# A change to a kernel

A Trainium2 kernel in raw Bass. Each change is traced through the code before it is run; then its result is given, and at the end why.

## The inputs

From the reference program:

~~~python
D_MODEL = 1024
BATCH = 1
SEQ = 1024
DEPTH = 1
N_META = 16
RWKV_HEADS = 8
HEAD_SIZE = 64
RWKV_WIDTH = RWKV_HEADS * HEAD_SIZE
CONV_GROUPS = 8
CONV_WIDTH = D_MODEL // 2
CONV_K = 3
DECAY_LORA = 64
AAA_LORA = 64
GATE_LORA = 128
N_EXPERTS = 32
TOP_K = 4
D_FF = D_MODEL
SWIGLU_ALPHA = 1.702
SWIGLU_LIMIT = 7.0
MOE_BLOCK = 128
NORM_EPS = 1e-5
LNX_EPS = 64e-5
IN_COLS = 3 * RWKV_WIDTH + 3 * CONV_WIDTH + 2 * D_MODEL
kernel_name = "hybrid_rwkv7_shortconv_moe_block"
_drawn_inputs = setup_inputs
def setup_inputs(seed: int = 0) -> dict:
    key = jax.random.key(seed)
    ks = iter(jax.random.split(key, 48))
    f32 = jnp.float32
    R, C, D = RWKV_WIDTH, CONV_WIDTH, D_MODEL
    def nrm(shape, scale):
        return scale * jax.random.normal(next(ks), shape, f32)
    def uni(shape):
        return jax.random.uniform(next(ks), shape, f32, 0.2, 0.8)
    n = jnp.arange(R, dtype=f32) / (R - 1)
    w0_base = (-6.5 + 5.0 * n ** 0.85)[None, :]
    return {
        "x": nrm((BATCH, SEQ, D), 1.0),
        "meta_tokens": nrm((N_META, D), 1.0),
        "ln1_g": 1.0 + nrm((DEPTH, D), 0.01),
        "w_in": nrm((DEPTH, D, IN_COLS), D ** -0.5),
        "mu_r": uni((DEPTH, R)),
        "mu_k": uni((DEPTH, R)),
        "mu_v": uni((DEPTH, R)),
        "mu_w": uni((DEPTH, D)),
        "mu_a": uni((DEPTH, D)),
        "mu_g": uni((DEPTH, D)),
        "w0": w0_base + nrm((DEPTH, R), 0.1),
        "w_w1": nrm((DEPTH, D, DECAY_LORA), D ** -0.5),
        "w_w2": nrm((DEPTH, DECAY_LORA, R), 0.1 * DECAY_LORA ** -0.5),
        "a0": nrm((DEPTH, R), 0.1),
        "w_a1": nrm((DEPTH, D, AAA_LORA), D ** -0.5),
        "w_a2": nrm((DEPTH, AAA_LORA, R), AAA_LORA ** -0.5),
        "w_g1": nrm((DEPTH, D, GATE_LORA), D ** -0.5),
        "w_g2": nrm((DEPTH, GATE_LORA, R), GATE_LORA ** -0.5),
        "k_k": 0.85 + nrm((DEPTH, R), 0.05),
        "k_a": 1.0 + nrm((DEPTH, R), 0.05),
        "r_k": nrm((DEPTH, R), 0.1),
        "lnx_g": 1.0 + nrm((DEPTH, R), 0.01),
        "lnx_b": nrm((DEPTH, R), 0.01),
        "w_o_rwkv": nrm((DEPTH, R, D), R ** -0.5),
        "conv_w": nrm((DEPTH, CONV_K, C), CONV_K ** -0.5),
        "w_o_conv": nrm((DEPTH, C, D), C ** -0.5),
        "w_o": nrm((DEPTH, D, D), D ** -0.5),
        "ln2_g": 1.0 + nrm((DEPTH, D), 0.01),
        "w_router": nrm((DEPTH, D, N_EXPERTS), D ** -0.5),
        "b_router": nrm((DEPTH, N_EXPERTS), 0.01),
        "w_e_gate": nrm((DEPTH, N_EXPERTS, D, D_FF), D ** -0.5),
        "b_e_gate": nrm((DEPTH, N_EXPERTS, D_FF), 0.01),
        "w_e_up": nrm((DEPTH, N_EXPERTS, D, D_FF), D ** -0.5),
        "b_e_up": nrm((DEPTH, N_EXPERTS, D_FF), 0.01),
        "w_e_down": nrm((DEPTH, N_EXPERTS, D_FF, D), D_FF ** -0.5),
        "b_e_down": nrm((DEPTH, N_EXPERTS, D), 0.01),
        "lnf_g": 1.0 + nrm((D,), 0.01),
    }
def setup_inputs(seed=0):
    import zlib
    import numpy as np
    out = dict(_drawn_inputs(seed))
    spreads = {}
    factors = {'mu_w': 8.0,
     'w_w1': 6.143,
     'w_w2': 4.264,
     'lnx_g': 13.944,
     'lnx_b': 13.353,
     'b_e_gate': 23.103,
     'b_e_up': 29.151,
     'b_e_down': 53.166,
     'lnf_g': 154.469,
     'ln2_g': 3.18,
     'b_router': 2.936}
    for name, (base, spread) in spreads.items():
        noise = np.random.default_rng([zlib.crc32(name.encode()), seed]).standard_normal(out[name].shape)
        drawn = base * np.exp(spread * noise) if base else spread * noise
        out[name] = jnp.asarray(drawn.astype(out[name].dtype))
    for name, factor in factors.items():
        out[name] = (out[name] * factor).astype(out[name].dtype)
    return out
~~~

## The kernel

This version passes the check below. Parts that the changes do not touch are left out, as marked.

~~~python
from contextlib import ExitStack
import concourse.bass as bass
from concourse import mybir
class Plan:
    def __init__(self, nc, at):
        self.nc, self.at = nc, at
    def __call__(self, name, shape, dt=mybir.dt.float32):
        size = 4
        for n in shape[1:]:
            size *= n
        t = self.nc.alloc_sbuf_tensor_at(name, shape, dt, offset=self.at)
        self.at += (size + 31) // 32 * 32
        return t[(slice(None),) * len(shape)]
def mixing_program(nc, ctx, a, bank, keep, shared):
    f32 = mybir.dt.float32
    f32r = mybir.dt.float32r
    u32 = mybir.dt.uint32
    ALU = mybir.AluOpType
    ACT = mybir.ActivationFunctionType
    AX = mybir.AxisListType
    D = 1024
    META = 16
    TOK = 1040
    NT = 10
    TP = TOK // NT
    KT = D // 128
    RW = 512
    NJ = RW // 128
    HS = 64
    NCH = 4
    CH = TOK // NCH
    NU = 2 * NT
    NB = NU // 4
    LEVELS = 7
    EPS = 1e-5
    LNX_EPS = 64e-5
    DECAY = 0.6065306597126334
    def sem(name):
        return ctx.enter_context(nc.semaphore(name))
# ... lines 40 to 43 left out
    START = shared['start']
    wk = Plan(nc, START)
    AT = wk("AT", [TP, NU, 4, TP])
# ... lines 47 to 52 left out
    X = wk("X", [TP, NU, 128])
# ... lines 54 to 56 left out
    S = wk("S", [128, NT + 1, HS])
    U = wk("U", [TP, NU, HS])
# ... lines 59 to 131 left out
    shared.update(mT=mT, wo_t=wo_t, after_wo=wk.at + 4 * KT * D)
    VEC = {}
# ... lines 134 to 139 left out
    JV = {name: i for i, name in enumerate(('mu_r', 'mu_k', 'mu_v', 'w0', 'a0', 'k_k', 'k_a', 'r_k', 'lnx_g', 'lnx_b'))}
    def pj(name):
        return vj[:, JV[name]:JV[name] + 1]
    TA = 'bkav'
    PE_J = ([('z', c) for c in range(NCH)] + [('p', 'r', 0), ('p', 'r', 1)] + [('n', c) for c in range(NCH)]
# ... lines 145 to 157 left out
    ACT_J = ([('p', 'k', c) for c in range(NCH)] + [(x, c) for c in range(NCH) for x in 'za'] + ['sq', ('p', 'r', 0), ('p', 'r', 1)]
# ... lines 159 to 162 left out
    DVE_J = (['k_d', 'k', 'kkr'] + [('cs', c) for c in range(NT)]
# ... lines 164 to 174 left out
    POOL_J = ['vj', 'w2', 'wg2', 'T0', 'R0']
    class Order:
        def __init__(self, sem, labels):
            self.sem, self.labels, self.next = sem, {x: i for i, x in enumerate(labels)}, 0
            assert len(self.labels) == len(labels)
        def done(self, eng, label, j, passed=None):
            eng.wait_ge(self.sem, j * len(self.labels) + self.labels[label] + 1)
            if passed is not None:
                eng.sem_inc(passed, 1)
        def mark(self, ins, label):
            assert self.labels[label] == self.next, label
            self.next = (self.next + 1) % len(self.labels)
            ins.then_inc(self.sem, 1)
# ... lines 188 to 232 left out
    def cols(w, c0, n=128):
        return w[:, bass.ds(c0, n)].rearrange("(k p) c -> p k c", p=128)
    def x_tile(t):
        if t == 0:
            return [((0, META), a['meta_tokens']), ((META, TP), a['x'][0:TP - META, :])]
        return [((0, TP), a['x'][TP * t - META:TP * (t + 1) - META, :])]
# ... lines 239 to 257 left out
        def load(i, c0):
            sp.dma_start(ring[:, i, :, :], cols(w_in, c0)).then_inc(ring_in[i], 16)
# ... lines 260 to 278 left out
        def load_gate(d, into, arrived, i):
            if i < 2:
                sp.dma_start(into[:, i, :, :], cols(w_in, d * 128 + 6 * RW + D * i)).then_inc(arrived[i], 16)
            else:
                sp.dma_start(into[:, 2, 0:4, :], cols(a['w_o_rwkv'], d * 128)).then_inc(arrived[2], 16)
                sp.dma_start(into[:, 2, 4:8, :], cols(a['w_o_conv'], d * 128)).then_inc(arrived[2], 16)
        def load_gates(d, into, arrived):
            for i in range(3):
                load_gate(d, into, arrived, i)
# ... lines 288 to 307 left out
        def step(ins):
            n[0] += 1
            ins.then_inc(pool_c, 1)
            pool.wait_ge(pool_c, n[0])
        def select(out, op, base, pattern, cm, fill):
            step(nc.gpsimd.affine_select(out=out, in_=out, compare_op=op, fill=fill, base=base, pattern=pattern,
                                         channel_multiplier=cm))
# ... lines 315 to 346 left out
    def evac_groups():
        return ((0, 4), (4, 8), (8, 10))
    def on_scalar(act):
        for t in range(NT):
# ... lines 351 to 358 left out
            if t == 1:
                act.wait_ge(vec_ps, 1)
                nc.scalar.activation(vec[:, :], bank[7][:, 0:84], ACT.Copy).then_inc(vec_done, 1)
        for m in range(2):
            for c in range(NCH):
                act.wait_ge(lora_ps, 4 * m + c + 1)
                nc.scalar.activation(o1[:, m, CH * c:CH * (c + 1)], bank[c % 2][:, 0:CH], ACT.Copy).then_inc(lora_ev, 1)
                nc.scalar.activation(o2[:, m, 1 + CH * c:1 + CH * (c + 1)], bank[2 + c % 2][:, 0:CH], ACT.Copy).then_inc(lora_ev, 1)
        act.wait_ge(lora_mix, 4)
        nc.scalar.activation(lw[0:64, :], o1[0:64, 0, :], ACT.Tanh).then_inc(lora_done, 1)
        nc.scalar.activation(lw[64:128, :], o1[64:128, 0, :], ACT.Copy).then_inc(lora_done, 1)
        nc.scalar.activation(lg[:, :], o1[:, 1, :], ACT.Sigmoid).then_inc(lora_done, 1)
        with act.Fori(0, NJ) as j:
            act.wait_ge(col_free, j + 1)
            pool_j.done(act, 'vj', j)
            def project_out(x, c, bk):
                act_j.mark(nc.scalar.activation(pb[:, 'rkv'.index(x), 2 + CH * c:2 + CH * (c + 1)], bank[bk][:, 0:CH], ACT.Copy),
                           ('p', x, c))
# ... lines 377 to 438 left out
        def tokens_hi(c):
            nc.scalar.activation(xm_hi[:, :, CH * c:CH * (c + 1)], xnT[:, :, CH * c:CH * (c + 1)], ACT.Copy
                                 ).then_inc(xm_hi_done, 1)
        def weights_hi(i, arrived):
            act.wait_ge(ring_in[i], arrived)
            nc.scalar.activation(ring_hi[:, i, :, :], ring[:, i, :, :], ACT.Copy).then_inc(ring_hi_done, 1)
        def weights2_hi(i, arrived):
            act.wait_ge(ring2_in[i], arrived)
            nc.scalar.activation(ring2_hi[i][:, :, :], ring2[:, i, :, :], ACT.Copy).then_inc(ring2_hi_done, 1)
        act.wait_ge(col_free, NJ + 1)
        tokens_hi(0)
# ... lines 450 to 481 left out
        def xnT_copy(t):
            dve.wait_ge(xnT_ps, t + 1)
            for h in range(2):
                nc.vector.tensor_tensor(xnT[:, 4 * h:4 * h + 4, TP * t:TP * (t + 1)],
                                        bank[2 * (t % 2) + h][:, 0:4 * TP].rearrange("p (k t) -> p k t", k=4),
                                        vec[:, VEC['ln1_g'] + 4 * h:VEC['ln1_g'] + 4 * h + 4].unsqueeze(2).to_broadcast(
                                            [128, 4, TP]), ALU.mult).then_inc(xnT_done, 1)
# ... lines 489 to 519 left out
        def tt(label, out, a_, b_, op):
            dve_j.mark(nc.vector.tensor_tensor(out, a_, b_, op), label)
        def stt(label, out, in0, s, in1, op0, op1):
            dve_j.mark(nc.vector.scalar_tensor_tensor(out=out, in0=in0, scalar=s, in1=in1, op0=op0, op1=op1), label)
        def chunks(x):
            return x.rearrange("p (c t) -> p c t", t=TP)
# ... lines 526 to 528 left out
            def shift_mix(x, dst):
                i = 'rkv'.index(x)
                act_j.done(dve, ('p', x, NCH - 1), j)
                tt(x + '_d', dst[:, :], pb[:, i, 1:TOK + 1], pb[:, i, 2:TOK + 2], ALU.subtract)
                dve_j.done(dve, x + '_d', j)
                stt(x, dst[:, :], dst[:, :], pj('mu_' + x), pb[:, i, 2:TOK + 2], ALU.mult, ALU.add)
# ... lines 535 to 608 left out
            dve_j.mark(nc.vector.tensor_copy(S[:, 1, :], np_[:, 0, :]), ('S', 0))
# ... lines 610 to 642 left out
        def tokens_lo(c):
            dve.wait_ge(xm_hi_done, c + 1)
            t = slice(CH * c, CH * (c + 1))
            nc.vector.tensor_tensor(xm_lo[:, :, t], xnT[:, :, t], xm_hi[:, :, t].bitcast(f32), ALU.subtract
                                    ).then_inc(xm_lo_done, 1)
        def weights_lo(i, n):
            dve.wait_ge(ring_hi_done, n)
            nc.vector.tensor_tensor(ring_lo[:, i, :, :], ring[:, i, :, :], ring_hi[:, i, :, :].bitcast(f32), ALU.subtract
                                    ).then_inc(ring_lo_done, 1)
        def weights2_lo(i, n):
            dve.wait_ge(ring2_hi_done, n)
            nc.vector.tensor_tensor(ring2_lo[:, i, :, :], ring2[:, i, :, :], ring2_hi[i][:, :, :].bitcast(f32), ALU.subtract
                                    ).then_inc(ring2_lo_done, 1)
# ... lines 656 to 701 left out
    def on_tensor(pe):
# ... lines 703 to 715 left out
        for m in range(2):
            for c in range(NCH):
# ... lines 718 to 723 left out
                ins.then_inc(lora_ps, 1)
        def mm(ps, lhsT, rhs, start=True, stop=True):
            return nc.tensor.matmul(ps, lhsT, rhs, start=start, stop=stop)
        def hp(h):
            return slice(HS * h, HS * (h + 1))
        def tp(c):
            return slice(TP * c, TP * (c + 1))
        def project_keys():
            for c in range(NCH):
                for k in range(KT):
                    ins = mm(bank[2 + c][:, 0:CH], ring[:, 1, k, :], xnT[:, k, CH * c:CH * (c + 1)], k == 0, k == KT - 1)
                ins.then_inc(k_ps, 1)
# ... lines 736 to 889 left out
        def three(ps, w_hi, w_lo, t, start, stop):
            mm(ps, w_hi, xm_hi[:, t[0], t[1]], start, False)
            mm(ps, w_hi, xm_lo[:, t[0], t[1]], False, False)
            return mm(ps, w_lo, xm_hi[:, t[0], t[1]], False, stop)
# ... lines 894 to 935 left out
def experts_program(nc, ctx, a, bank, shared, out):
# ... lines 937 to 939 left out
    ALU = mybir.AluOpType
    ACT = mybir.ActivationFunctionType
    AX = mybir.AxisListType
    D = 1024
    META = 16
    TOK = 1040
    NT = 10
    TP = TOK // NT
    KT = D // 128
    E = 32
    TOPK = 4
    LIMIT = 7.0
    ALPHA = 1.702
    EPS = 1e-5
    ROWS = 128
    OV = 32
    WIDE = ROWS + OV
    MAXR = shared['rounds']
    MAXB = shared['blocks']
    HK, HC = 4, 512
    NPIECE = 12
    NRING = 4
    NRAW = 6
    LEAD = 3
    NGOT = 5
# ... lines 965 to 968 left out
    def sem(name):
        return ctx.enter_context(nc.semaphore(name))
    gate_ps, up_ps, y_ps, ov_ps, tx_ps, ta_ps = bank[0], bank[1], bank[2:4], bank[4:6], bank[6], bank[7]
# ... lines 972 to 1004 left out
    before = rt("before", [TP, NT + 1, E])
# ... lines 1006 to 1034 left out
    def raw_piece(j):
        s = j % NRAW
        return raw_first[:, s, :, :] if s < 4 else raw_rest[:, s - 4, :, :]
# ... lines 1038 to 1043 left out
    x_ov = ex("x_ov", [128, KT, OV])
# ... lines 1045 to 1052 left out
    a_ov = ex("a_ov", [128, KT, OV])
    y_rows = ex("y_rows", [ROWS, D])
    yo_rows = ex("yo_rows", [128, 2, 128])
# ... lines 1056 to 1088 left out
    bias_lo_done = sem("bias_lo_done")
    bias_out = sem("bias_out")
    kind_done = sem("kind_done")
    def sems(name, n):
        return [sem(f"{name}{i}") for i in range(n)]
    raw_in = sems("raw_in", NRAW)
    hi_done = sem("hi_done")
    lo_done = sem("lo_done")
    piece_used = sem("piece_used")
    bias_got = sem("bias_got")
    gu_read = sems("gu_read", 2)
    sig_done = sems("sig_done", 2)
    glu_mid = sems("glu_mid", 2)
    glu_done = sems("glu_done", 2)
    aT_ps = sems("aT_ps", 2)
    ahi_done = sem("ahi_done")
    alo_done = sem("alo_done")
    aov_done = sem("aov_done")
    y_read = sems("y_read", 2)
    pe_passed = sem("pe_passed_e")
    idx_in = sems("idx_in", 2)
# ... lines 1110 to 1126 left out
    X_WIDE = (7, 8, 9, 10)
    LAST_COUNTS = (TOK - 1) // ROWS
    def x_bank(f, wide):
        return ov_ps[0] if f == 1 and not wide else tx_ps
    def piece_of(j):
        if j < 8:
            return (w_gate, w_up)[j // 2 % 2], j % 2, j // 4
        return w_down, (j - 8) // 2, j % 2
    def on_sync(sp):
# ... lines 1136 to 1148 left out
                sp.dma_start(bias_rows_d[:, :, 1, :], bias_lo.bitcast(f32)).then_inc(bias_out, 16)
        sp.wait_ge(table_done, 1)
        n_wide = sp.value_load(starts[0:1, MAXR + 1:MAXR + 2], min_val=1, max_val=E)
        rounds = sp.value_load(table[0:1, MAXR + 1:MAXR + 2], min_val=2, max_val=MAXR - 1)
        sp.wait_ge(hn_out[0], 16 * (NT // 2))
        sp.wait_ge(hn_out[1], 16 * (NT // 2))
        sp.wait_ge(bias_out, 32)
        def load(e_reg, n, j, wide):
            if wide:
                sp.wait_ge(piece_used, n + 1 - NRAW + NRING)
            else:
                sp.wait_ge(lo_done, n + 1 - NRAW + NRING)
            sp.sem_inc(sp_passed, 1)
            load_now(e_reg, j)
        def load_now(e_reg, j):
            w, kh, ch = piece_of(j)
            sp.dma_start(raw_piece(j).rearrange("p k c -> p (k c)"),
                         w[bass.ds(e_reg, 1), kh, ch, :, :].rearrange("a p c -> (a p) c")).then_inc(raw_in[j % NRAW], 16)
        e0 = sp.value_load(table[0:1, 0:1], min_val=0, max_val=E - 1)
        sp.wait_ge(lo_done, NRING)
        for j in range(NRAW):
            load_now(e0, j)
        for first, last, wide in ((0, n_wide, True), (n_wide, rounds, False)):
            with sp.Fori(first, last) as r:
                e = sp.value_load(table[0:1, bass.ds(r, 1)], min_val=0, max_val=E - 1)
                e_next = sp.value_load(table[0:1, bass.ds(r + 1, 1)], min_val=0, max_val=E - 1)
                for j in range(NRAW, NPIECE + NRAW):
                    load(e if j < NPIECE else e_next, r * NPIECE + j, j % NPIECE, wide)
        sp.wait_ge(piece_used, rounds * NPIECE + NRING)
        sp.sem_inc(sp_passed, 1)
        sp.dma_start(gf_b, lnf_g.partition_broadcast(TP)).then_inc(gf_in, 16)
        for t in range(NT):
            sp.wait_ge(fin_done, t + 1)
            if t == 0:
                sp.dma_start(out[0:TP - META, :], fin[META:TP, 0, :]).then_inc(out_done[0], 16)
            else:
                sp.dma_start(out[TP * t - META:TP * (t + 1) - META, :], fin[:, t % 2, :]).then_inc(out_done[t % 2], 16)
        sp.wait_ge(out_done[0], 16 * (NT // 2))
        sp.wait_ge(out_done[1], 16 * (NT // 2))
    def on_gpsimd(pool):
# ... lines 1189 to 1194 left out
        nc.gpsimd.iota(iota_e, pattern=[[1, E]], base=0, channel_multiplier=0,
                       allow_small_or_imprecise_dtypes=True).then_inc(pool_const, 1)
        nc.gpsimd.iota(iota_q, pattern=[[1, MAXR + 1]], base=0, channel_multiplier=0,
                       allow_small_or_imprecise_dtypes=True).then_inc(pool_const, 1)
        nc.gpsimd.memset(kind_f, 1.0).then_inc(pool_const, 1)
        pool.wait_ge(pool_const, 6)
# ... lines 1201 to 1224 left out
        def gather(r, wide):
            start = pool.value_load(starts[0:1, bass.ds(r, 1)], min_val=0, max_val=(MAXB - 2) * ROWS)
            pool.dma_start(idx_t[:, 0:1], rowtok_d[bass.ds(start, ROWS), :]).then_inc(idx_in[0], 16)
            if wide:
                pool.dma_start(idx_t[0:OV, 1:2], rowtok_d[bass.ds(start + ROWS, OV), :]).then_inc(idx_in[1], 16)
            pool.wait_ge(idx_in[0], r * 16 + 16)
            pool.sem_inc(pool_passed, 1)
            nc.gpsimd.indirect_dma_start(out=x_rows, out_offset=None, in_=hn_d,
                                         in_offset=bass.IndirectOffsetOnAxis(ap=idx_t[:, 0:1], axis=0)).then_inc(rows_in[0], 16)
            if wide:
                pool.wait_ge(idx_in[1], r * 16 + 16)
                pool.sem_inc(pool_passed, 1)
                nc.gpsimd.indirect_dma_start(out=xo_rows[0:OV, :], out_offset=None, in_=hn_d,
                                             in_offset=bass.IndirectOffsetOnAxis(ap=idx_t[0:OV, 1:2], axis=0)
                                             ).then_inc(rows_in[1], 16)
        def get_biases(r):
            e = pool.value_load(table[0:1, bass.ds(r, 1)], min_val=0, max_val=E - 1)
            pool.dma_start(bias_t[0:6, :], bias_d[bass.ds(e, 1), :, :].rearrange("a n c -> (a n) c")).then_inc(bias_got, 16)
        gather(0, True)
        get_biases(0)
        for first, last, wide in ((0, n_wide, True), (n_wide, rounds, False)):
            with pool.Fori(first, last) as r:
                pool.wait_ge(rows_in[0], r * 16 + 16)
                if wide:
                    pool.wait_ge(rows_in[1], r * 16 + 16)
                pool.wait_ge(xT_ps[3 if wide else 1], r + 1)
                gather(r + 1, wide)
                pool.wait_ge(piece_used, r * NPIECE + 10 + NRING)
                pool.sem_inc(pool_passed, 1)
                get_biases(r + 1)
        pool.wait_ge(y_out[0], rounds * 16 + 16)
        pool.wait_ge(y_out[1], n_wide * 64 + 64)
        pool.wait_ge(bias_got, rounds * 16 + 16)
        pool.wait_ge(lo_done, rounds * NPIECE + NRING + LEAD)
        for s in range(LEAD, NRAW):
            pool.wait_ge(raw_in[s], rounds * 16 * (NPIECE // NRAW) + 16)
        pool.wait_ge(hi_done, rounds * NPIECE + NRING)
        pool.sem_inc(pool_passed, 1)
        for t in range(NT):
# ... lines 1264 to 1270 left out
    def on_scalar(act):
        for t in range(NT + 1):
            if t == 3:
                act.wait_ge(bias_in, 48)
                nc.scalar.activation(bias_hi, bias_rows, ACT.Copy).then_inc(bias_hi_done, 1)
                act.wait_ge(pool_const, 8)
                nc.scalar.activation(kind_row, kind_f, ACT.Copy).then_inc(kind_done, 1)
                nc.scalar.activation(kind_ov, kind_f[:, :, 0:OV], ACT.Copy).then_inc(kind_done, 1)
            if t >= 1:
                u = t - 1
# ... lines 1281 to 1283 left out
                for h in range(2):
                    nc.scalar.activation(hnT[:, u % 2, 4 * h:4 * h + 4, :],
                                         bank[4 + h][:, 0:4 * TP].rearrange("p (k t) -> p k t", k=4),
                                         ACT.Copy).then_inc(hnT_done, 1)
            if t < NT:
                act.wait_ge(wo_add, 2 * (t + 1))
# ... lines 1290 to 1300 left out
        def split_hi(n, use, j):
            act.wait_ge(raw_in[j % NRAW], use)
            act.wait_ge(piece_used, n + 1)
            nc.scalar.activation(w_hi[:, j % NRING, :, :], raw_piece(j), ACT.Copy).then_inc(hi_done, 1)
        def x_hi_part(r, f, wide):
            act.wait_ge(xT_ps[f], r + 1)
            tx = x_bank(f, wide)[:, :].rearrange("p (k s) -> p k s", k=4)
            if f < 2:
                nc.scalar.activation(x_hi[:, 4 * f:4 * f + 4, :], tx, ACT.Copy).then_inc(xhi_done[f], 1)
            else:
                nc.scalar.activation(x_ov[:, 4 * (f - 2):4 * (f - 2) + 4, :], tx[:, :, 0:OV], ACT.Copy).then_inc(xov_done[f - 2], 1)
        def a_hi_part(r, h):
            act.wait_ge(aT_ps[0], r * 2 + h + 2)
            nc.scalar.activation(a_hi[:, 4 * h:4 * h + 4, :], ta_ps[:, :].rearrange("p (k s) -> p k s", k=4),
                                 ACT.Copy).then_inc(ahi_done, 1)
        def a_ov_part(r, h):
            act.wait_ge(aT_ps[1], r * 2 + h + 2)
            nc.scalar.activation(a_ov[:, 4 * h:4 * h + 4, :], ta_ps[:, 0:128].rearrange("p (c s) -> p c s", c=4),
                                 ACT.Copy).then_inc(aov_done, 1)
        for j in range(NRING):
            split_hi(j, 16, j)
        for f in range(4):
            x_hi_part(0, f, True)
        for first, last, wide in ((0, n_wide, True), (n_wide, rounds, False)):
            with act.Fori(first, last) as r:
                for j in range(NPIECE):
                    jn = j + NRING
                    if j == 8:
                        a_hi_part(r, 1)
                        if wide:
                            x_hi_part(r + 1, 1, wide)
                    split_hi(r * NPIECE + jn, r * (16 * NPIECE // NRAW) + 16 * (jn // NRAW) + 16, jn % NPIECE)
                    if j in (10, 11):
                        n = j - 10
                        if j == 10:
                            act.wait_ge(y_out[0], r * 16 + 16)
                            if wide:
                                act.wait_ge(y_out[1], r * 64 + 64)
                        act.wait_ge(piece_used, r * NPIECE + j + 1 + NRING)
                        nc.scalar.activation(y_rows[:, HC * n:HC * (n + 1)], y_ps[n][:, :], ACT.Copy).then_inc(y_read[0], 1)
                        if wide:
                            nc.scalar.activation(yo_rows[:, n, :], ov_ps[n][:, 0:128], ACT.Copy).then_inc(y_read[1], 1)
                    if j in (1, 5):
                        h = j // 4
                        act.wait_ge(gu_read[0], r * 4 + 2 * h + 3)
                        act.wait_ge(glu_done[0], r * 2 + h + 1)
                        nc.scalar.activation(s_t, g_t, ACT.Sigmoid, scale=ALPHA).then_inc(sig_done[0], 1)
                        if wide:
                            act.wait_ge(gu_read[1], r * 4 + 2 * h + 3)
                            act.wait_ge(glu_done[1], r * 2 + h + 1)
                            nc.scalar.activation(s_ov, g_ov, ACT.Sigmoid, scale=ALPHA).then_inc(sig_done[1], 1)
                    if j == 4 and wide:
                        a_hi_part(r, 0)
                    if j == 5:
                        if wide:
                            a_ov_part(r, 0)
                        else:
                            a_hi_part(r, 0)
                    if j == 7:
                        for f in range(1 if wide else 2):
                            x_hi_part(r + 1, f, wide)
                    if wide:
                        if j == 9:
                            a_ov_part(r, 1)
                        if j in (9, 10):
                            x_hi_part(r + 1, X_WIDE.index(j), wide)
                act.wait_ge(y_read[0], r * 2 + 4)
                start = act.value_load(starts[0:1, bass.ds(r, 1)], min_val=0, max_val=(MAXB - 2) * ROWS)
                act.dma_start(ys_d[bass.ds(start, ROWS), :], y_rows).then_inc(y_out[0], 16)
                if wide:
                    act.wait_ge(y_read[1], r * 2 + 4)
                    for c in range(4):
                        act.dma_start(ys_d[bass.ds(start + ROWS, OV), :].rearrange("t (n c x) -> c t n x", n=2, c=4)[c],
                                      yo_rows[OV * c:OV * (c + 1), :, :]).then_inc(y_out[1], 16)
        for t in range(NT):
            act.wait_ge(sum_done, TOPK * (t + 1))
# ... lines 1377 to 1382 left out
    def on_vector(dve):
        steps = [0]
        def link(ins):
            steps[0] += 1
            ins.then_inc(route, 1)
            dve.wait_ge(route, steps[0])
# ... lines 1389 to 1393 left out
        def choose(u):
            dve.wait_ge(logit_ps, u + 1)
            nc.vector.tensor_tensor(lg[:, u % 2, :], bank[6 + u % 2][0:TP, 0:E], br_b, ALU.add).then_inc(lg_read, 1)
            dve.wait_ge(lg_read, u + 1)
            link(nc.vector.max(top_v[:, u, :], lg[:, u % 2, :]))
            nc.vector.max_index(top_i[:, u, :], top_v[:, u, :], lg[:, u % 2, :]).then_inc(top_done, 1)
        for t in range(NT):
            if t % 2 == 0:
                dve.wait_ge(h_in[t // 2], 48 if t == 0 else 32)
            for n in range(2):
                dve.wait_ge(wo_ps, 2 * t + n + 1)
# ... lines 1405 to 1499 left out
        def split_lo(n, j):
            dve.wait_ge(hi_done, n + 1)
            nc.vector.tensor_tensor(w_lo[:, j % NRING, :, :], raw_piece(j),
                                    w_hi[:, j % NRING, :, :].bitcast(f32), ALU.subtract).then_inc(lo_done, 1)
        def x_lo_part(r, f, wide):
            dve.wait_ge(xhi_done[f], r + 1)
            part = (slice(None), slice(4 * f, 4 * f + 4), slice(None))
            nc.vector.tensor_tensor(x_lo[part], x_bank(f, wide)[:, :].rearrange("p (k s) -> p k s", k=4), x_hi[part].bitcast(f32),
                                    ALU.subtract).then_inc(xlo_done[f], 1)
        def a_lo_part(r, h):
            dve.wait_ge(ahi_done, r * 2 + h + 1)
            part = (slice(None), slice(4 * h, 4 * h + 4), slice(None))
            nc.vector.tensor_tensor(a_lo[part], ta_ps[:, :].rearrange("p (k s) -> p k s", k=4), a_hi[part].bitcast(f32),
                                    ALU.subtract).then_inc(alo_done, 1)
        for j in range(LEAD):
            split_lo(j, j)
        for f in range(2):
            x_lo_part(0, f, True)
        for first, last, wide in ((0, n_wide, True), (n_wide, rounds, False)):
            main = (gate_ps[:, :], up_ps[:, :], g_t, s_t, u_t)
            over_ = (ov_ps[0][:, 0:128], ov_ps[1][:, 0:128], g_ov, s_ov, u_ov)
            tiles = (main, over_) if wide else (main,)
            with dve.Fori(first, last) as r:
                for j in range(NPIECE):
                    h = j // 4
                    if j in (1, 5):
                        dve.wait_ge(piece_used, r * NPIECE + j + 1 + NRING)
                        for t, (gp, up, g, s, u) in enumerate(tiles):
                            nc.vector.tensor_scalar(g, gp, LIMIT, None, ALU.min).then_inc(gu_read[t], 1)
                    if j in (3, 7):
                        dve.wait_ge(piece_used, r * NPIECE + j + 1 + NRING)
                        for t, (gp, up, g, s, u) in enumerate(tiles):
                            dve.wait_ge(aT_ps[t], r * 2 + h + 1)
                            nc.vector.tensor_scalar(u, up, LIMIT, -LIMIT, ALU.min, ALU.max).then_inc(gu_read[t], 1)
                        for t, (gp, up, g, s, u) in enumerate(tiles):
                            dve.wait_ge(gu_read[t], r * 4 + 2 * h + 4)
                            nc.vector.scalar_tensor_tensor(out=u, in0=u, scalar=1.0, in1=g, op0=ALU.add, op1=ALU.mult
                                                           ).then_inc(glu_mid[t], 1)
                        for t, (gp, up, g, s, u) in enumerate(tiles):
                            dve.wait_ge(glu_mid[t], r * 2 + h + 1)
                            dve.wait_ge(sig_done[t], r * 2 + h + 1)
                            nc.vector.tensor_tensor(u, u, s, ALU.mult).then_inc(glu_done[t], 1)
                    if j == 6 and not wide:
                        a_lo_part(r, 0)
                    if j == 7 and wide:
                        x_lo_part(r + 1, 0, wide)
                    if j == 8:
                        a_lo_part(r, 1)
                    if j == (8 if wide else 9):
                        x_lo_part(r + 1, 1, wide)
                    split_lo(r * NPIECE + j + LEAD, (j + LEAD) % NPIECE)
                    if j == 4 and wide:
                        a_lo_part(r, 0)
                    if j == 8 and not wide:
                        x_lo_part(r + 1, 0, wide)
        dve.wait_ge(gf_in, 16)
        def finish(t):
            dve.wait_ge(fstd_done, t + 1)
            nc.vector.reciprocal(frs[:, t:t + 1], frs[:, t:t + 1]).then_inc(frs_done, 1)
            dve.wait_ge(frs_done, t + 1)
            if t >= 2:
                dve.wait_ge(out_done[t % 2], 16 * (t // 2))
            nc.vector.scalar_tensor_tensor(out=fin[:, t % 2, :], in0=h_all[:, t, :], scalar=frs[:, t:t + 1], in1=gf_b,
                                           op0=ALU.mult, op1=ALU.mult).then_inc(fin_done, 1)
# ... lines 1564 to 1574 left out
    def on_tensor(pe):
        def project_out(t, n):
            if t == 0:
                pe.wait_ge(wo_in[n], 16)
            if t >= 2:
                pe.wait_ge(wo_add, 2 * (t - 2) + n + 1)
            for k in range(KT):
                ins = nc.tensor.matmul(bank[2 * (t % 2) + n][0:TP, :], mT[:, k, TP * t:TP * (t + 1)],
                                       wo_t[:, k, 512 * n:512 * (n + 1)], start=k == 0, stop=k == KT - 1)
            ins.then_inc(wo_ps, 1)
# ... lines 1585 to 1613 left out
        nc.tensor.matmul(bank[0][0:TP, 0:NT * E], ones[:, 0:TP], before[:, 0:NT, :].rearrange("p t e -> p (t e)"),
                         start=False, stop=True).then_inc(rank_ps, 1)
        nc.tensor.matmul(bank[1][0:TP, 0:E], ones[:, 0:TP], before[:, NT, :], start=True, stop=True).then_inc(rank_ps, 1)
        pe.wait_ge(table_done, 1)
        n_wide = pe.value_load(starts[0:1, MAXR + 1:MAXR + 2], min_val=1, max_val=E)
        rounds = pe.value_load(table[0:1, MAXR + 1:MAXR + 2], min_val=2, max_val=MAXR - 1)
        pe.wait_ge(kind_done, 1)
        def x_part(r, f, wide):
            pe.wait_ge(rows_in[f // 2], r * 16 + 16)
            if wide and f in (1, 2):
                pe.wait_ge(xlo_done[f - 1], r + 1)
            if f == 3:
                pe.wait_ge(xov_done[0], r + 1)
            for k in range(4):
                c = (4 * (f % 2) + k) * 128
                ins = nc.tensor.transpose(x_bank(f, wide)[:, k * 128:(k + 1) * 128], (x_rows, xo_rows)[f // 2][:, c:c + 128], ident[:, :])
            ins.then_inc(xT_ps[f], 1)
        def a_part(r, h, wide):
            pe.wait_ge(glu_done[0], r * 2 + h + 2)
            pe.wait_ge(alo_done, r * 2 + h + 1)
            if wide:
                pe.wait_ge(aov_done, r * 2 + h + 1)
            for k in range(4):
                ins = nc.tensor.transpose(ta_ps[:, k * 128:(k + 1) * 128], u_t[:, k * 128:(k + 1) * 128], ident[:, :])
            ins.then_inc(aT_ps[0], 1)
        def a_ov_part(r, h):
            pe.wait_ge(glu_done[1], r * 2 + h + 2)
            pe.wait_ge(alo_done, r * 2 + h + 2)
            nc.tensor.transpose(ta_ps[:, 0:128], u_ov, ident[:, :]).then_inc(aT_ps[1], 1)
        def products(ps, m_hi, m_lo, slot, k0, start, stop):
            for k in range(HK):
                hi, lo = m_hi[:, k0 + k, :], m_lo[:, k0 + k, :]
                nc.tensor.matmul(ps[:, :], hi, w_hi[:, slot, k, :], start=start and k == 0, stop=False)
                nc.tensor.matmul(ps[:, :], hi, w_lo[:, slot, k, :], start=False, stop=False)
                ins = nc.tensor.matmul(ps[:, :], lo, w_hi[:, slot, k, :], start=False, stop=stop and k == HK - 1)
            return ins
        def ov_products(ps, m, j, k0, start, stop):
            for k in range(HK):
                for c in range(4):
                    ins = nc.tensor.matmul(ps[OV * c:OV * (c + 1), 0:128], m[:, k0 + k, :], raw_piece(j)[:, k, 128 * c:128 * (c + 1)],
                                           start=start and k == 0, stop=stop and k == HK - 1)
            return ins
        def ov_bias(ps, kind, c0, start, stop):
            for c in range(4):
                ins = nc.tensor.matmul(ps[OV * c:OV * (c + 1), 0:128], kind_ov[:, kind, :],
                                       bias_t[:, c0 + 128 * c:c0 + 128 * (c + 1)].bitcast(f32), start=start, stop=stop)
            return ins
        for f in range(4):
            x_part(0, f, True)
        for first, last, wide in ((0, n_wide, True), (n_wide, rounds, False)):
            with pe.Fori(first, last) as r:
                for j in range(8):
                    g, h = j // 2, j // 4
                    ps = (gate_ps, up_ps)[g % 2]
                    pe.wait_ge(lo_done, r * NPIECE + j + 1 + NRING)
                    if j == 0:
                        for f in range(2):
                            pe.wait_ge(xlo_done[f], r + 1)
                    if j % 2 == 0:
                        pe.wait_ge(gu_read[0], r * 4 + g + 1)
                    ins = products(ps, x_hi, x_lo, j % NRING, HK * (j % 2), j % 2 == 0, False)
                    if j == 1:
                        pe.wait_ge(bias_got, r * 16 + 16)
                    if j % 2 == 1:
                        ins = nc.tensor.matmul(ps[:, :], kind_row[:, g % 2, :], bias_t[:, HC * h:HC * (h + 1)],
                                               start=False, stop=True)
                    if wide:
                        if j == 0:
                            for f in range(2):
                                pe.wait_ge(xov_done[f], r + 1)
                        if j in (0, 2):
                            pe.wait_ge(y_read[1], r * 2 + 1 + j // 2)
                        if j % 2 == 0:
                            pe.wait_ge(gu_read[1], r * 4 + g + 1)
                        ins = ov_products(ov_ps[g % 2], x_ov, j, HK * (j % 2), j % 2 == 0, False)
                        if j % 2 == 1:
                            ins = ov_bias(ov_ps[g % 2], g % 2, HC * h, False, True)
                    ins.then_inc(piece_used, 1)
                    if j == 4 and wide:
                        a_part(r, 0, wide)
                    if j == 5:
                        if wide:
                            a_ov_part(r, 0)
                        else:
                            a_part(r, 0, wide)
                for j in range(8, NPIECE):
                    n, k0 = j % 2, HK * ((j - 8) // 2)
                    if j == 9:
                        a_part(r, 1, wide)
                    if wide:
                        x_part(r + 1, X_WIDE.index(j - 1), wide)
                    elif j == 8:
                        for f in range(2):
                            x_part(r + 1, f, wide)
                    pe.wait_ge(lo_done, r * NPIECE + j + 1 + NRING)
                    pe.wait_ge(alo_done, r * 2 + 2 + (j - 8) // 2)
                    if j < 10:
                        pe.wait_ge(y_read[0], r * 2 + 1 + n)
                        nc.tensor.matmul(y_ps[n][:, :], kind_row[:, 2, :], bias_t[:, HC * n:HC * (n + 1)],
                                         start=True, stop=False)
                    ins = products(y_ps[n], a_hi, a_lo, j % NRING, k0, False, j >= 10)
                    if wide:
                        if j == 10:
                            a_ov_part(r, 1)
                        pe.wait_ge(aov_done, r * 2 + 2 + (j - 8) // 2)
                        if j < 10:
                            pe.wait_ge(gu_read[1], r * 4 + 5 + n)
                            ov_bias(ov_ps[n], 2, HC * n, True, False)
                        ins = ov_products(ov_ps[n], a_ov, j, k0, False, j >= 10)
                    ins.then_inc(piece_used, 1)
            if wide:
                pe.wait_ge(aov_done, n_wide * 2 + 1)
                pe.wait_ge(y_read[1], n_wide * 2 + 2)
                for f in range(2):
                    pe.wait_ge(xov_done[f], n_wide + 1)
                pe.sem_inc(pe_passed, 1)
    return on_sync, on_gpsimd, on_scalar, on_vector, on_tensor
def program(nc, a, out):
    f32 = mybir.dt.float32
    u32 = mybir.dt.uint32
    TOK, D, E, TOPK, ROWS = 1040, 1024, 32, 4, 128
    TP, NT = 104, 10
    MINB = TOK * TOPK // ROWS
    MAXB = (TOK * TOPK + E * (ROWS - 1)) // ROWS + 4
    MAXR = (TOK * TOPK + E * (ROWS - 1)) // ROWS + 2
    with ExitStack() as ctx:
        bank = [ctx.enter_context(nc.psum_tensor(f"bank{i}", [128, 512], f32)) for i in range(8)]
        hn_d = nc.dram_tensor("hn_d", (TOK, D), f32).ap()
        ys_d = nc.dram_tensor("ys_d", (MAXB * ROWS, D), f32).ap()
        rowtok_d = nc.dram_tensor("rowtok_d", (MAXB * ROWS, 1), u32).ap()
        bias_d = nc.dram_tensor("bias_d", (E, 6, D), f32).ap()
        keep = Plan(nc, (nc.sbuf_base + 63) // 64 * 64)
        shared = dict(ident=keep("ident", [128, 128]), eps_t=keep("eps_t", [128, 1]))
        shared.update(gates=keep("gates", [TP, NT, TOPK]), dest=keep("dest", [TP, NT * TOPK], u32))
# ... lines 1748 to 1751 left out
        shared['zero_out'] = ctx.enter_context(nc.semaphore("zero_out"))
        for name in ("wo_add", "gate_mul"):
            shared[name] = ctx.enter_context(nc.semaphore(name))
        shared["h_in"] = [ctx.enter_context(nc.semaphore(f"h_in{n}")) for n in range(NT // 2)]
        shared["wo_in"] = [ctx.enter_context(nc.semaphore(f"wo_in{n}")) for n in range(2)]
        ys_rest = [ys_d[b * ROWS:(b + 2) * ROWS, :].rearrange("(p b) d -> p (b d)", b=2) for b in range(MINB, MAXB, 2)]
        shared.update(hn_d=hn_d, ys_d=ys_d, rowtok_d=rowtok_d, bias_d=bias_d, blocks=MAXB, rounds=MAXR, ys_rest=ys_rest,
                      rowtok_rows=rowtok_d.rearrange("(q s) a -> q (s a)", s=ROWS), zeroed=16 * (1 + len(ys_rest)))
# ... lines 1760 to 1764 left out
        def _(sp):
            for part in (mixing, experts):
                part[0](sp)
        @block.gpsimd
        def _(pool):
            for part in (mixing, experts):
                part[1](pool)
        @block.scalar
        def _(act):
            for part in (mixing, experts):
                part[2](act)
        @block.vector
        def _(dve):
            for part in (mixing, experts):
                part[3](dve)
        @block.tensor
        def _(pe):
            for part in (mixing, experts):
                part[4](pe)
_INS = ['x', 'meta_tokens', 'ln1_g', 'w_in', 'mu_r', 'mu_k', 'mu_v', 'mu_w', 'mu_a', 'mu_g', 'w0', 'w_w1', 'w_w2', 'a0', 'w_a1', 'w_a2',
        'w_g1', 'w_g2', 'k_k', 'k_a', 'r_k', 'lnx_g', 'lnx_b', 'w_o_rwkv', 'conv_w', 'w_o_conv', 'w_o', 'ln2_g', 'w_router', 'b_router',
        'w_e_gate', 'b_e_gate', 'w_e_up', 'b_e_up', 'w_e_down', 'b_e_down', 'lnf_g']
def kernel(**inputs):
# ... lines 1788 to 1793 left out
    for name in _INS:
# ... lines 1795 to 1798 left out
        ap = nc.dram_tensor(f"in_{name}", x.shape, _mybir.dt.from_np(x.dtype), kind="ExternalInput").ap()
        a[name] = ap if name in ('meta_tokens', 'lnf_g') else ap[0]
    out = nc.dram_tensor("out_0", (1024, 1024), _mybir.dt.float32, kind="ExternalOutput").ap()
# ... lines 1802 to 1805 left out
~~~

## The check

Each version is built for the chip and then run in the instruction-level simulator with its race detector on. The run must end, and the outputs must be finite and agree with the reference within bounds. A version can fail by a data race, a semaphore race, a deadlock, NaN or inf, wrong values, a read of memory that it has not written, or a refusal by the build. The simulator fills memory that was never written with NaN and refuses most reads of bytes that still belong to an earlier tile.

## Change 1, to the kernel above

~~~diff
--- before.py
+++ after.py
@@ -1095,6 +1095,7 @@
     hi_done = sem("hi_done")
     lo_done = sem("lo_done")
     piece_used = sem("piece_used")
+    ov_used = sem("ov_used")
     bias_got = sem("bias_got")
     gu_read = sems("gu_read", 2)
     sig_done = sems("sig_done", 2)
@@ -1155,7 +1156,7 @@
         sp.wait_ge(bias_out, 32)
         def load(e_reg, n, j, wide):
             if wide:
-                sp.wait_ge(piece_used, n + 1 - NRAW + NRING)
+                sp.wait_ge(ov_used, n + 1 - NRAW)
             else:
                 sp.wait_ge(lo_done, n + 1 - NRAW + NRING)
             sp.sem_inc(sp_passed, 1)
@@ -1249,7 +1250,10 @@
                     pool.wait_ge(rows_in[1], r * 16 + 16)
                 pool.wait_ge(xT_ps[3 if wide else 1], r + 1)
                 gather(r + 1, wide)
-                pool.wait_ge(piece_used, r * NPIECE + 10 + NRING)
+                if wide:
+                    pool.wait_ge(ov_used, r * NPIECE + 10)
+                else:
+                    pool.wait_ge(piece_used, r * NPIECE + 10 + NRING)
                 pool.sem_inc(pool_passed, 1)
                 get_biases(r + 1)
         pool.wait_ge(y_out[0], rounds * 16 + 16)
@@ -1338,8 +1342,10 @@
                                 act.wait_ge(y_out[1], r * 64 + 64)
                         act.wait_ge(piece_used, r * NPIECE + j + 1 + NRING)
                         nc.scalar.activation(y_rows[:, HC * n:HC * (n + 1)], y_ps[n][:, :], ACT.Copy).then_inc(y_read[0], 1)
-                        if wide:
-                            nc.scalar.activation(yo_rows[:, n, :], ov_ps[n][:, 0:128], ACT.Copy).then_inc(y_read[1], 1)
+                        if wide and j == 11:
+                            act.wait_ge(ov_used, r * NPIECE + NPIECE)
+                            for n in range(2):
+                                nc.scalar.activation(yo_rows[:, n, :], ov_ps[n][:, 0:128], ACT.Copy).then_inc(y_read[1], 1)
                     if j in (1, 5):
                         h = j // 4
                         act.wait_ge(gu_read[0], r * 4 + 2 * h + 3)
@@ -1525,10 +1531,14 @@
                     if j in (1, 5):
                         dve.wait_ge(piece_used, r * NPIECE + j + 1 + NRING)
                         for t, (gp, up, g, s, u) in enumerate(tiles):
+                            if t == 1:
+                                dve.wait_ge(ov_used, r * NPIECE + j + 1)
                             nc.vector.tensor_scalar(g, gp, LIMIT, None, ALU.min).then_inc(gu_read[t], 1)
                     if j in (3, 7):
                         dve.wait_ge(piece_used, r * NPIECE + j + 1 + NRING)
                         for t, (gp, up, g, s, u) in enumerate(tiles):
+                            if t == 1:
+                                dve.wait_ge(ov_used, r * NPIECE + j + 1)
                             dve.wait_ge(aT_ps[t], r * 2 + h + 1)
                             nc.vector.tensor_scalar(u, up, LIMIT, -LIMIT, ALU.min, ALU.max).then_inc(gu_read[t], 1)
                         for t, (gp, up, g, s, u) in enumerate(tiles):
@@ -1677,18 +1687,17 @@
                     if j % 2 == 1:
                         ins = nc.tensor.matmul(ps[:, :], kind_row[:, g % 2, :], bias_t[:, HC * h:HC * (h + 1)],
                                                start=False, stop=True)
-                    if wide:
-                        if j == 0:
+                    ins.then_inc(piece_used, 1)
+                    if wide and j % 2 == 1:
+                        if j == 1:
                             for f in range(2):
                                 pe.wait_ge(xov_done[f], r + 1)
-                        if j in (0, 2):
+                        if j in (1, 3):
                             pe.wait_ge(y_read[1], r * 2 + 1 + j // 2)
-                        if j % 2 == 0:
-                            pe.wait_ge(gu_read[1], r * 4 + g + 1)
-                        ins = ov_products(ov_ps[g % 2], x_ov, j, HK * (j % 2), j % 2 == 0, False)
-                        if j % 2 == 1:
-                            ins = ov_bias(ov_ps[g % 2], g % 2, HC * h, False, True)
-                    ins.then_inc(piece_used, 1)
+                        pe.wait_ge(gu_read[1], r * 4 + g + 1)
+                        ov_products(ov_ps[g % 2], x_ov, j - 1, 0, True, False)
+                        ov_products(ov_ps[g % 2], x_ov, j, HK, False, False)
+                        ov_bias(ov_ps[g % 2], g % 2, HC * h, False, True).then_inc(ov_used, 2)
                     if j == 4 and wide:
                         a_part(r, 0, wide)
                     if j == 5:
@@ -1712,15 +1721,18 @@
                         nc.tensor.matmul(y_ps[n][:, :], kind_row[:, 2, :], bias_t[:, HC * n:HC * (n + 1)],
                                          start=True, stop=False)
                     ins = products(y_ps[n], a_hi, a_lo, j % NRING, k0, False, j >= 10)
+                    ins.then_inc(piece_used, 1)
                     if wide:
                         if j == 10:
                             a_ov_part(r, 1)
-                        pe.wait_ge(aov_done, r * 2 + 2 + (j - 8) // 2)
-                        if j < 10:
-                            pe.wait_ge(gu_read[1], r * 4 + 5 + n)
-                            ov_bias(ov_ps[n], 2, HC * n, True, False)
-                        ins = ov_products(ov_ps[n], a_ov, j, k0, False, j >= 10)
-                    ins.then_inc(piece_used, 1)
+                        if n == 1:
+                            pe.wait_ge(aov_done, r * 2 + 2 + (j - 8) // 2)
+                            for m in range(2):
+                                if j == 9:
+                                    pe.wait_ge(gu_read[1], r * 4 + 5 + m)
+                                    ov_bias(ov_ps[m], 2, HC * m, True, False)
+                                ins = ov_products(ov_ps[m], a_ov, j - 1 + m, k0, False, j == 11)
+                            ins.then_inc(ov_used, 2)
             if wide:
                 pe.wait_ge(aov_done, n_wide * 2 + 1)
                 pe.wait_ge(y_read[1], n_wide * 2 + 2)
~~~

### Trace

1. Hunks in order.
 - New semaphore `ov_used`.
 - Sync `load`, wide: waits `ov_used >= n+1-NRAW` where it waited `piece_used`. It guards the six `raw_piece` slots.
 - GpSimd, wide: `get_biases(r+1)` waits `ov_used >= r*12+10`. It guards `bias_t`.
 - Scalar: both `yo_rows` copies (from `ov_ps[0]`, `ov_ps[1]`) move to j == 11, behind `ov_used >= r*12+12`.
 - Vector: the `ov_ps` reads at j = 1, 5, 3, 7 gain `ov_used >= r*12+j+1`.
 - Tensor, j < 8: `piece_used` fires after the main products. Overflow work for pieces j-1 and j runs at odd j, then `ov_used` += 2.
 - Tensor, j >= 8: the same, with pairs (8,9) at j=9 and (10,11) at j=11.

2. Values of `ov_used`. Per wide round the increments come at j = 1, 3, 5, 7, 9, 11, leaving 12r+2, 4, 6, 8, 10, 12. Vector waits for 2, 6, 4, 8; GpSimd for 10; Scalar for 12. Each equals a value reached when the named pair is finished. Only Tensor increments it, and matmuls complete in program order, as the Trainium skill's TensorE page states, so no two increments compete. Nothing printed clears it. The offset `NRING` is rightly absent, since no printed line seeds `ov_used`.

3. Are raw slots overwritten too early? Load n refills the slot of piece n-6. Round 0: n=6 waits 1, met at 2, with pieces 0 and 1 read. n=7 waits 2. n=11 waits 6, met at j=5. n=17 waits 12, met at j=11. In round 1, n=18 waits 13, met at 14, after piece 12. In the last wide round n = 12*n_wide+5 waits 12*n_wide, the final total. The first narrow load, n = 12*n_wide+6, replaces a narrow piece that only the splits read, and waits on `lo_done`. The splits of wide piece n-6 are covered as well: Tensor passed `lo_done` for that piece before the overflow products. No slot is lost.

4. Do the overflow products still read the right piece? At j=3: `ov_products(ov_ps[1], x_ov, 2, 0, True, False)`, then piece 3 with k0=4. Formerly j=2 used k0=0 and j=3 used k0=4. At j=9: m=0 gives piece 8 into `ov_ps[0]`, m=1 gives piece 9 into `ov_ps[1]`, k0=0. At j=11: pieces 10 and 11, k0=4, stop. The mapping is identical to the old one.

5. PSUM flags. Each c writes its own 32-partition quadrant. `start and k == 0` fires once per quadrant and group, for piece j-1; piece j has start False. At j=9 `ov_bias(..., True, False)` opens each group before its products. Main products between two parts of the group go to `y_ps`, other banks, so they clear none of its bits. The sum stays whole from j=9 to j=11.

6. Could Tensor overwrite `ov_ps` while it is read? At j=1 it waits `y_read[1] >= 2r+1` and `gu_read[1] >= 4r+1`; at j=3, 2r+2 and 4r+2; at j=5, 4r+3; at j=7, 4r+4; at j=9, 4r+5 and 4r+6. With r=1, y_read values 3 and 4 are the Scalar reads of banks 0 and 1 in round 0 (given two seeded, consistent with `y_read[1] >= 2r+4` before the output DMA). The Scalar loop takes n=0 first, so value 3 stands for bank 0. Vector reads gate at j=1 behind 12r+2 while Tensor may write only `ov_ps[1]`; a different bank. The seeds are in omitted lines, but the constants are unchanged.

7. Scalar hunk: n is rebound inside `for n in range(2)`. The `y_rows` copy using the old n precedes it, and nothing later in that trip uses n. `yo_rows` reuse is behind `y_out[1] >= r*64+64` at j=10, earlier in the same round. The DMA waits `y_read[1] >= 2r+4`, both copies.

8. The operands `x_ov` and `a_ov`. `x_ov` for r+1 is written after `xT_ps[2]` at 10 and `xT_ps[3]` at 11; Tensor's last `x_ov` product is at 7, in order before both. The wait for `xov_done` moved to j=1, ahead of the first use. It also guards `tx_ps`, whose next writer is `x_part(r+1, 0)` at j=8, still after. `a_ov` half 0 is read at 9 and rewritten after `aT_ps[1]` at j=5 of the next round; half 1 is read at 11 and rewritten after the j=10 transpose. Both are ordered.

9. `bias_t`: the last reads are the main bias at 8, 9 and `ov_bias` at 9, all before the increment to 12r+10. `bias_got` at j=1 precedes `ov_bias` at j=1. `kind_ov` was written by Scalar long before `xov_done`, which Tensor passes first.

10. Is there a wait cycle? Scalar at j=9 splits piece 13: needs piece 9's `piece_used` and load 13, which needs `ov_used` 8, from j=7. It then waits in `a_ov_part(r,1)` for Tensor's j=10. Tensor's j=9 overflow needs `aov_done >= 2r+2` (Scalar j=5) and `gu_read[1] >= 4r+6` (Vector j=7). Vector's j=7 needs `ov_used` 8 and `aT_ps[1]` from Tensor j=5. At j=10 Tensor has piece 10 and reaches the transpose. Tensor's j=11 overflow needs `aov_done >= 2r+3`, Scalar's j=9. Scalar's j=11 splits piece 15, needing `ov_used` 10 and piece 11's main products, whose increment precedes the overflow; then it waits 12. Nothing points backwards.

11. Next round's start, r=1: Tensor j=0 to 3 needs pieces 12 to 15, all split by Scalar before its `yo_rows` copies or in that trip. Vector j=1 waits 14, Tensor j=1 waits `y_read[1] >= 3`, which Scalar gives once `ov_used` is 12. Scalar j=1 sigmoid needs `gu_read[1] >= 4r+3`, from Vector j=1. This goes forward.

12. Transition. Tensor waits `y_read[1] >= 2*n_wide+2` before narrow rounds, where `ov_ps[0]` becomes a transpose bank. The sync tail now waits a `piece_used` that, were the last round wide, would precede the last overflow products. 1040*4 rows over 32 experts average 130, and an expert above 160 presumably needs a narrow round afterwards; a skewed router makes some very likely. The table's making is not printed.

13. Legality. No new operand or dtype appears. `then_inc(ov_used, 2)` on a matmul is new: the Trainium skill's overview says compute semaphores increment by 1, while DMA adds 16 through the same call. Whether 2 is refused is not settled by printed lines. One more semaphore must fit; the total is partly unprinted. Both remain small risks of a refusal.

14. Weighing: no ordering fault was found. The riskiest new access is the delayed read of an even piece in `raw_piece(j - 1)`, closed by `sp.wait_ge(ov_used, n + 1 - NRAW)` with the increment after both pieces. The forecast is a pass, with a build refusal over the increment of 2 as the main remaining doubt.

Verdict before the run: it passes the check (chance of passing: 84 in 100).

### Result

The version passed the check. It also gave the right result on a Trainium2 chip.

## Why change 1 passed

A near version failed with a data race:

~~~text
RaceCondition: Single-core race (core 0)
WRITE(bias_t_199) without proper synchronization with prior op READ(bias_t_199) which is PE instruction #7020, but this WRITE is only synchronized with PE instructions through #7019. The current op is SDMA packets on SWDGE queue 0 (qPoolDynamic) engines 0,1,2,3,4,5 (#49 on engine 0).
Prior Instruction I-8116 :  PE Matmult wait:S[gu_read1]>=R[PE_tmp_8113] out=[dt.float32@bank4_set:[[512, 32], [1, 128]]] in=[dt.float32@bias_t_199_set:[[1024, 128], [1, 128]], dt.float32@kind_ov_132_set+64:[[96, 128], [1, 32]]] start_tensor_calc=True stop_tensor_calc=False tile_size=(128, 32) tile_position=(0, 0) 
[cut]
~~~

From that version to this one:

~~~diff
--- before.py
+++ after.py
@@ -1251,5 +1251,8 @@
                 pool.wait_ge(xT_ps[3 if wide else 1], r + 1)
                 gather(r + 1, wide)
-                pool.wait_ge(piece_used, r * NPIECE + 10 + NRING)
+                if wide:
+                    pool.wait_ge(ov_used, r * NPIECE + 10)
+                else:
+                    pool.wait_ge(piece_used, r * NPIECE + 10 + NRING)
                 pool.sem_inc(pool_passed, 1)
                 get_biases(r + 1)
~~~

The easiest place to break is `bias_t`. The change moves `ins.then_inc(piece_used, 1)` ahead of the overflow work. At j == 9, `piece_used` therefore reaches r*12+14 (seed of 4 included) while `ov_bias(ov_ps[m], 2, HC * m, True, False)` has still to read `bias_t` for both m. The hunk `pool.wait_ge(ov_used, r * NPIECE + 10)` keeps `get_biases(r + 1)` behind those reads, because `ov_used` reaches 12r+10 only with the last product after them.

The near version kept the `piece_used` wait. Its message names the pair: the SWDGE write of `bias_t` against Matmult #7020, which reads `bias_t` and `kind_ov` at +64 (kind 2), goes to bank4 (`ov_ps[0]`) and waits on `gu_read1`. That is the first matmul of `ov_bias` at j == 9. "Only synchronized with PE instructions through #7019" likely marks the last main product, which carries `piece_used`. The rule, from the message, is that a semaphore orders only what precedes its increment. In the old placement the increment followed the overflow reads, and that protected them.

The raw slots follow the same pattern. `sp.wait_ge(ov_used, n + 1 - NRAW)` is met only after both pieces of a pair are read. In narrow rounds no overflow reader exists, so `lo_done` suffices for the raw slots and `piece_used` for `bias_t`.

The trace in hindsight. Step 9 decided it: all `bias_t` reads, `ov_bias` at j == 9 included, precede the increment to 12r+10. That is the very read the near version's message names. Step 14 ranked the raw slots as the riskiest access instead, which was a choice of emphasis; the near run shows the `bias_t` wait was also essential.



The pass settles step 13: `then_inc(ov_used, 2)` on a matmul builds, the added semaphore fits, and the right result was obtained on a chip. Step 6 inferred its seeds from the constants. Step 12 rested on left-out table code and a guess about narrow rounds; a run whose last round is wide is not run as far as the page shows.

To carry over. When a completion increment is moved ahead of some of an iteration's reads, list every buffer those later reads touch, and check that each refill of it, DMA writes on another queue included, waits on an increment that follows the last of them.
